# A change to a kernel

A Trainium2 kernel in raw Bass. Each change is traced through the code before it is run; then its result is given, and at the end why.

## The inputs

From the reference program:

~~~python
D_MODEL = 1024
BATCH = 1
SEQ = 256
DEPTH = 2
MEM_LEN = 256
HEAD_DIM = 64
SELF_WIDTH = 3 * D_MODEL // 4
N_MOBA_HEADS = SELF_WIDTH // HEAD_DIM
N_DIFF_HEADS = SELF_WIDTH // (2 * HEAD_DIM)
N_MEM_HEADS = 4
MEM_WIDTH = N_MEM_HEADS * HEAD_DIM
A_IN = 3 * SELF_WIDTH + MEM_WIDTH
B_IN = SELF_WIDTH + MEM_WIDTH
D_FF = 4 * D_MODEL
MOBA_BLOCK = 256
MOBA_TOPK = 3
Q_BLOCK = 128
MOBA_Q_CHUNK = 32
ROPE_THETA = 10000.0
EPS = 1e-6
NEG = -1e30
N_A_LAYERS = DEPTH // 2
N_B_LAYERS = DEPTH - N_A_LAYERS
DEPTH_2 = 1
CHUNK = 64
MIX_WIDTH = D_MODEL
A_WIDTH = MIX_WIDTH // 2
B_WIDTH = MIX_WIDTH - A_WIDTH
A_HEADS = A_WIDTH // HEAD_DIM
B_HEADS = B_WIDTH // HEAD_DIM
KV_LATENT = 128
IDX_HEADS = 4
IDX_DIM = 32
TOPK_MAX = 256
NUM_BUCKETS = 32
MAX_DISTANCE = 128
ROPE_BASE = 10000.0
RMS_EPS = 1e-6
GN_EPS = 1e-5
FFN_HIDDEN = ((-(-(8 * D_MODEL) // 3) + 255) // 256) * 256
IN_WIDTH = sum(IN_SIZES)
IN_OFFSETS = [int(o) for o in np.cumsum(IN_SIZES)[:-1]]
def setup_inputs(seed=0):
    out = dict(first_inputs(seed))
    for name, value in second_inputs(seed + 1).items():
        if name != "x":
            out[name + "_2"] = value
    return out
def setup_inputs(seed=0):
    import zlib
    import numpy as np
    out = dict(_drawn_inputs(seed))
    spreads = {}
    factors = {'a_lambda': 3.282,
     'a_mem_norm': 8.0,
     'kv_norm': 4.868,
     'b_norm_attn': 8.0,
     'b_mem_norm': 8.0,
     'q_norm_w_2': 8.0,
     'k_norm_w_2': 8.0,
     'kv_norm_w_2': 6.984,
     'rel_bias_2': 5.981,
     'ret_gn_w_2': 7.887,
     'ret_gn_b_2': 6.938,
     'norm2_w_2': 4.229}
    for name, (base, spread) in spreads.items():
        noise = np.random.default_rng([zlib.crc32(name.encode()), seed]).standard_normal(out[name].shape)
        drawn = base * np.exp(spread * noise) if base else spread * noise
        out[name] = __import__('jax').numpy.asarray(drawn.astype(out[name].dtype))
    for name, factor in factors.items():
        out[name] = (out[name] * factor).astype(out[name].dtype)
    return out
~~~

## The kernel

This version passes the check below. Parts that the changes do not touch are left out, as marked.

~~~python
from contextlib import ExitStack
import math
import numpy as np
import concourse.bass as bass
from concourse import mybir
F32 = mybir.dt.float32
F32R = mybir.dt.float32r
BF16 = mybir.dt.bfloat16
ACT = mybir.ActivationFunctionType
ALU = mybir.AluOpType
AX_X = mybir.AxisListType.X
P = 128
TOK = 256
NT = TOK // P
D = 1024
KT = D // P
DH = 64
# ... lines 18 to 28 left out
EPS = 1e-6
GN_EPS = 1e-5
# ... lines 31 to 39 left out
SCALE = DH ** -0.5
# ... lines 41 to 45 left out
def shape_tables():
    half = DH // 2
# ... lines 48 to 68 left out
def build(nc, A, out):
# ... lines 70 to 91 left out
    count.rstd, count.rope, count.exp, count.relu2, count.osq, count.ss = 0, 0, 0, 0, 0, 0
    count.decayed, count.w, count.dots = 0, 0, 0
    free = {}
    def add(kind):
        st = Step()
        st.kind = kind
        STEPS.append(st)
        return st
    ctx = ExitStack()
    with ctx:
        def sb(name, shape, dt=F32):
            return ctx.enter_context(nc.sbuf_tensor(name, shape, dt))
        def sem(name):
            return ctx.enter_context(nc.semaphore(name))
        raw = sb("raw", [P, RING, UK * COLS])
        whi = sb("whi", [P, RING, UK * COLS], F32R)
        wlo = sb("wlo", [P, RING, UK * COLS], F32R)
        x = sb("x", [P, NT, D])
        set_hi = [sb(f"set{i}_hi", [P, KT, TOK], F32R) for i in range(2)]
        set_lo = [sb(f"set{i}_lo", [P, KT, TOK], F32R) for i in range(2)]
        o_nat = sb("o_nat", [P, NT, D])
        zq = sb("zq", [P, 2, NT, COLS])
        rt = sb("rope_tmp", [P, 2, COLS])
        qk = sb("qk", [P, 24, TOK])
        v = sb("v", [P, NT, SELF])
        e = sb("e", [P, 2, COLS])
        wT = sb("wT", [P, 2, COLS])
        memkv = sb("memkv", [P, 2, COLS])
        rope1 = sb("rope1_sb", [P, NT, 4 * 32])
        rope2 = sb("rope2_sb", [P, NT, 4 * 32])
        ident = sb("ident", [P, P])
        identb = sb("identb", [P, P], BF16)
        cmask = sb("cmask", [P, P], BF16)
        flip = sb("flip", [P, P])
        tri = sb("tri", [P, P])
        gcol = sb("gcol", [P, len(GAINS) * KT])
        subln = sb("subln", [P, P])
        kvn = sb("kvn", [P, P])
        qkn = sb("qkn", [P, 2, DH])
        wukv = sb("wukv", [P, 2, DH])
        dec = sb("dec", [P, NT, 16])
# ... lines 133 to 139 stand in the diff
        hidden = zq[:, 0, :, :]
        zs = o_nat[:, 0, 0:2 * SMALL].rearrange("p (t n) -> p t n", t=2)
        sn = o_nat[:, 1, 0:768].rearrange("p (t b n) -> p t b n", t=2, b=3)
# ... lines 143 to 156 left out
        def col(n):
            ncol[0] += n
            assert ncol[0] <= STATS, ncol
            return stat[:, ncol[0] - n:ncol[0]]
        pb = lambda n: ctx.enter_context(nc.psum_tensor(n, [P, COLS], F32))
# ... lines 162 to 164 left out
        Ob = [pb(f"outp{i}") for i in range(2)]
# ... lines 166 to 171 left out
        mul_done = sem("mul_done")
# ... lines 173 to 182 left out
        osq_done = sem("osq_done")
        o_evac = sem("o_evac")
        resid_done = sem("resid_done")
        ss_done = sem("ss_done")
        rstd_done = sem("rstd_done")
# ... lines 188 to 196 left out
        qn_done = sem("qn_done")
        qsq_done = sem("qsq_done")
        decayed = sem("decayed")
        yc_done = sem("yc_done")
        ysq_done = sem("ysq_done")
# ... lines 202 to 209 stand in the diff
        consts_made = sem("consts_made")
        mem_landed, x_landed, consts_landed = sem("mem_landed"), sem("x_landed"), sem("consts_landed")
# ... lines 212 to 233 left out
        def evacuate(u, pieces, scale, slot=None, slot_free=None, silu=False):
            st = add("evacuate")
            st.u, st.pieces, st.scale, st.chunk = u, pieces, scale, count.chunk
# ... lines 237 to 251 left out
        LOW, HIGH, ALL = slice(0, DH), slice(DH, P), slice(0, P)
# ... lines 253 to 264 left out
        def o_use():
            n = count.o
            count.o += 1
            f = free["O", n % 2]
            free["O", n % 2] = (o_evac, n + 1)
            return n, f
        ITEMS = []
        def scores(kind, pair, t, q, k, need):
            it = Step()
            it.kind, it.pair, it.t, it.q, it.k, it.need = kind, pair, t, q, k, need
            it.n, it.buf, it.i, it.nm = P * (t + 1), len(ITEMS) % 2, len(ITEMS), col(2)
            it.rs, it.before = col(2), ITEMS[-2] if len(ITEMS) > 1 else None
# ... lines 277 to 283 stand in the diff
            ITEMS.append(it)
            st = add("scores")
# ... lines 286 to 296 left out
        def attend(it, vneed):
            it.o, it.o_free = o_use()
            it.vneed = vneed
            if it.kind == "diff":
                count.osq += 1
# ... lines 302 to 307 stand in the diff
            st.half, st.bank, st.u, st.scale, st.r = half, bank, u, scale, count.resid
            count.resid += 2
# ... lines 310 to 312 left out
        def statistics(src, ready, factor=None, kind="plain"):
            st = add("statistics")
            st.src, st.ready, st.n, st.ss, st.rs = src, ready, count.rstd, col(2), col(2)
            st.what, st.factor = kind, factor
            if kind == "final":
                st.ss2, st.r2 = col(2), col(2)
            st.sums = count.ss
            count.ss += 2 if kind == "final" else 1
            count.rstd += 2 if kind == "final" else 1
            st.n_done = count.rstd
# ... lines 323 to 327 left out
        st = add("setup")
        st.lam = col(5)
# ... lines 330 to 344 left out
        rs_mem = statistics(mem_nat, (mem_landed, 16))
        m1 = [turn_operand(mem_nat, h, [(g_at("a_mem_norm"), 1, UK * h)], (mem_landed, 16), None)[-1] for h in range(2)]
        rs_x = statistics(x, (x_landed, 16))
# ... lines 348 to 390 left out
        def diff_item(h, t):
            return scores("diff", h, t, h, qk[:, 16 + h, :], h_use[h // 2])
# ... lines 393 to 408 left out
        r2 = rope(0, 512, rope1)
# ... lines 410 to 413 left out
        h_use.append(turn_heads(zq[:, 0], [0, 1, 2, 3], qk_pieces(4), rope_ready(r2.rope))[-1])
# ... lines 415 to 424 left out
        def finish_attention(w, items, o_half, last_qset_unit, xset, gains, vneed, ready1=None):
            ua, ub, uc, ud = out_units(w)
            o1 = turn_operand(o_nat, 0, [(None, 0, 0)], (o_evac, o_half), 2 * last_qset_unit + 2)[-1]
            attend(items[0], vneed); attend(items[1], vneed)
            multiply(ua, 0, 0, o1, "P", True, False)
            mix(items[2]); mix(items[3]); turn_weights(items[2]); turn_weights(items[3])
            attend(items[2], vneed)
            o_all = attend(items[3], vneed)
            o2 = turn_operand(o_nat, 1, [(None, 0, UK)], ready1 or (o_evac, o_all), 2 * last_qset_unit + 2)[-1]
# ... lines 434 to 454 left out
        def mlp(w_up, w_down, hset, use0, r1, gain):
# ... lines 456 to 458 left out
            stt = statistics(x, (resid_done, r1.r + 2), kind="square")
# ... lines 460 to 470 left out
        def mlp_end(base, gains, scale):
# ... lines 472 to 474 left out
            r0 = residual(0, "S", ul, scale)
            multiply(ul + 1, uset, UK, count.t - 1, "O", False, True)
            a = turn_operand(x, 0, gains(0), (resid_done, r0.r + 2), 0)[-1]
            r1 = residual(1, "O", ul + 1, scale)
# ... lines 479 to 491 left out
        rs_b = statistics(x, (resid_done, r1.r + 2))
# ... lines 493 to 544 left out
        st = add("late_loads")
        st.o, st.e = count.o, ITEMS[-1].exp + 1
# ... lines 547 to 558 left out
        rs_2 = statistics(x, (resid_done, r1.r + 2), kind="final", factor=a1 + 1)
        mul_chunk_half(qa, 1, 0, xb)
        evacuate(qa[1], [((0, 512), lambda t: zq[:, 0, t, :])], rs_2, slot_free=zfree[0])
        qn = add("query_norm")
        qn.chunk, qn.ss = count.chunk, [col(8) for _ in range(2)]
        qn.rs = [col(8) for _ in range(2)]
        mul_chunk_half(sm, 0, 0, xb)
        qa_use = turn_heads(zq[:, 0], [0, 1, 2, 3], heads(0, 0, 4), lambda t: (qn_done, t + 1))[-1]
# ... lines 567 to 569 left out
        st = add("small_norm")
        st.chunk, st.ss = count.chunk, [col(1) for _ in range(2)]
        st.rs = [col(1) for _ in range(2)]
# ... lines 573 to 578 left out
        def index_scores(t):
# ... lines 580 to 583 left out
            st.m8, st.ind = col(8), col(4)
# ... lines 585 to 590 left out
        kava.use, kava.s, kava.ss, kava.rs = sn_use, s_use((kava_done, 1)), col(2), col(2)
# ... lines 592 to 594 left out
        st = add("shared_key_norm")
        st.st = kava
        st = add("select")
        st.st = i0
# ... lines 599 to 606 left out
        st = add("select")
        st.st = i1
# ... lines 609 to 614 left out
        st = add("gain_load")
        st.free = zfree[0]
# ... lines 617 to 622 left out
        st = add("bias_load")
        st.s = d[-1].s
# ... lines 625 to 645 left out
        o1 = turn_operand(o_nat, 0, [(None, 1, 0)], (o_evac, o_a), 0)[-1]
# ... lines 647 to 652 left out
        st = add("group_norm")
        st.ro, st.o_end, st.gate, st.mu = ro, ro[0][0] + 8, gate_ready, [col(8) for _ in range(2)]
        st.va, st.rs = [col(8) for _ in range(2)], [col(8) for _ in range(2)]
        o2 = turn_operand(o_nat, 1, [(None, 1, UK)], (ob_done, 2), 0)[-1]
# ... lines 657 to 668 left out
        def unit_fdown(j):
            return unit(A["w_down_2"][0], j * FCHUNK, [(0, D)], nk=2)
# ... lines 671 to 677 left out
        rs_f = statistics(x, (resid_done, r.r + 2))
        multiply(fbase + 1, 0, UK, use1, "P", False, True)
        st = add("ffn")
        st.base, st.uset, st.hset, st.t0, st.hi0 = fbase, 1, 0, count.t, count.hi
        st.relu0, st.rs = count.relu2, rs_f
        st.freed = {b: [free[b, t] for t in range(NT)] for b in "SO"}
        st = add("store")
        st.u, st.rs, st.r = len(UNITS) - 1, rs_f, count.resid
# ... lines 686 to 702 left out
        def _(sp):
            def load(u):
                if prev[u] is not None:
                    sp.wait_ge(hi_done, prev[u] + 1)
                    sp.wait_ge(lo_done, prev[u] + 1)
                dst = shaped(raw, u)
                for src, ks, cs in UNITS[u].parts:
                    sp.dma_start(dst[:, ks, cs], src).then_inc(landed[slot[u]], 16)
            def load_mlp(base, w_up, w_down):
                with sp.Fori(0, CHUNKS - 1) as j:
                    for c in range(4):
# ... lines 714 to 716 left out
                        dst = shaped(raw, u)
                        for i in range(2):
# ... lines 719 to 723 left out
                            sp.dma_start(dst[:, 2 * i:2 * i + 2, :], src.rearrange("(k p) n -> p k n", p=P))\
                              .then_inc(landed[slot[u]], 16)
            def load_ffn(base):
                with sp.Fori(1, FCHUNKS - 2) as j:
                    for c in range(3):
# ... lines 729 to 731 left out
                        dst = shaped(raw, u)
                        for i in range(2):
                            if c < 2:
                                wsrc = A[("w_gate_2", "w_up_2")[i]][0]
                                src = wsrc[c * UK * P:(c + 1) * UK * P, bass.ds(j * FCHUNK + FCHUNK, FCHUNK)]
                                d_ = dst[:, :, i * FCHUNK:(i + 1) * FCHUNK]
                            else:
                                src = A["w_down_2"][0][bass.ds(j * FCHUNK + i * P, P), :]
                                d_ = dst[:, i:i + 1, :]
# ... lines 741 to 760 left out
        def _(pool):
            chain = [0]
            def behind(ins):
# ... lines 764 to 769 stand in the diff
                    pool.wait_ge(chunk_evac, 2 * (st.chunk - 1) + t + 1)
                    if st.rope or t:
                        pool.wait_ge(rope_done, 2 * st.rope + t)
                    z = zq[:, st.slot, t, 0:st.n].rearrange("p (h d) -> p h d", d=DH)
                    zh = zq[:, st.slot, t, 0:st.n].rearrange("p (h x d) -> p h x d", x=2, d=DH // 2)
                    t1 = rt[:, 0, 0:st.n].rearrange("p (h d) -> p h d", d=DH)
                    t2 = rt[:, 1, 0:st.n].rearrange("p (h x d) -> p h x d", x=2, d=DH // 2)
                    cos = st.table[:, t, 0:64].unsqueeze(1).broadcast_to([P, nh, DH])
                    pool.tensor_tensor(t1, z, cos, ALU.mult)
                    for i in range(2):
                        sin = st.table[:, t, 64 + 32 * i:96 + 32 * i].unsqueeze(1).broadcast_to([P, nh, DH // 2])
                        last = pool.tensor_tensor(t2[:, :, i, :], zh[:, :, 1 - i, :], sin, ALU.mult)
                    behind(last)
                    pool.tensor_tensor(zq[:, st.slot, t, 0:st.n], rt[:, 0, 0:st.n], rt[:, 1, 0:st.n], ALU.add)\
                        .then_inc(rope_done, 1)
            for st in STEPS:
                if st.kind == "setup":
# ... lines 787 to 794 stand in the diff
                                       pattern=[[-1, P]], channel_multiplier=1).then_inc(consts_made, 1)
                    pool.affine_select(out=identb[:], in_=identb[:], compare_op=ALU.not_equal, fill=1.0, base=0,
# ... lines 797 to 804 left out
                    pool.wait_ge(bias_vec, 1)
                    pool.dma_start(bias_dram, biasvec).then_inc(bias_stored, 16)
# ... lines 807 to 812 stand in the diff
                elif st.kind == "query_norm":
# ... lines 814 to 826 stand in the diff
                        pool.wait_ge(*st.gate)
                        pool.wait_ge(gn_landed, 32)
                        behind(pool.tensor_tensor(y, y, gn[:, 0, :], ALU.mult))
                        behind(pool.tensor_tensor(y, y, gn[:, 1, :], ALU.add))
# ... lines 831 to 849 stand in the diff
                act.wait_ge(landed[slot[u]], 32 * fills[u])
                if prev[u] is not None:
# ... lines 852 to 887 left out
            def silu(st, multiplied):
                for t in range(NT):
                    act.wait_ge(mul_done, multiplied + (t + 1))
                    act.activation(zq[:, 1, t, 0:FCHUNK], Pb[t][:, 0:FCHUNK], ACT.Silu, scale=st.rs.rs[:, t:t + 1])\
# ... lines 892 to 894 left out
            for st in STEPS:
                if st.kind == "setup":
                    act.dma_start(mem_nat[:], A["mem"][0].rearrange("(t p) n -> p t n", p=P)).then_inc(mem_landed, 16)
                    for i, g in enumerate(GAINS):
                        g_ap = A[g] if len(A[g].shape) == 1 else A[g][0]
# ... lines 900 to 902 left out
                    def spread(dst, src):
                        act.dma_start(dst, src.partition_broadcast(P)).then_inc(consts_landed, 16)
                    spread(subln[:], A["a_subln"][0])
# ... lines 906 to 910 left out
                    for dst, name in ((rope1, "rope1"), (rope2, "rope2"), (dec, "decays")):
                        act.dma_start(dst[:], A[name].rearrange("(t p) n -> p t n", p=P)).then_inc(consts_landed, 16)
# ... lines 913 to 920 left out
                    act.activation(st.lam[:, 2:4], st.lam[:, 0:2], ACT.Exp).then_inc(lam_exp, 1)
                elif st.kind == "multiply":
                    split_hi(st.u + AHEAD)
                elif st.kind == "statistics":
# ... lines 925 to 937 stand in the diff
                        act.wait_ge(t_full, n + 1)
                        if st.set_free and b == 0:
                            act.wait_ge(mul_done, st.set_free)
                        for g, s, k0 in st.gains:
                            k = k0 + 2 * b
                            if g is None:
                                ins = act.activation(set_hi[s][:, k:k + 2, :], Tb[n % 2][:], ACT.Copy)
                            else:
                                kk = 4 * st.half + 2 * b
                                act.wait_ge(gain_cols, 2)
                                for i in range(2):
                                    ins = act.activation(set_hi[s][:, k + i, :], Tb[n % 2][:, i * TOK:(i + 1) * TOK],
                                                         ACT.Copy, scale=gcol[:, g + kk + i:g + kk + i + 1])
                        ins.then_inc(t_hi, 1)
                elif st.kind == "evacuate":
                    act.wait_ge(rstd_done, st.scale.n_done)
                    for t in range(NT):
# ... lines 955 to 957 left out
                        for i, ((a, b), dst) in enumerate(st.pieces):
                            ins = act.activation(dst(t), Pb[t][:, a:b], ACT.Silu if st.silu else ACT.Copy,
                                                 scale=st.scale.rs[:, t:t + 1])
                        ins.then_inc(chunk_evac, 1)
                elif st.kind == "scores":
# ... lines 963 to 968 left out
                    for c in range(2):
                        dst = e[:, it.buf, c * it.n:(c + 1) * it.n]
                        src = Sb[it.s % 2][:, c * it.n:(c + 1) * it.n]
                        ins = act.activation(dst, src, ACT.Exp, bias=it.nm[:, c:c + 1], scale=SCALE,
                                             accum_out=it.rs[:, c:c + 1])
                    ins.then_inc(exp_done, 1)
                elif st.kind == "attend":
# ... lines 976 to 984 stand in the diff
                    act.dma_start(btoep, biases(0)).then_inc(late_landed, 16)
# ... lines 986 to 992 left out
                elif st.kind == "index_scores":
                    for b in range(4 // st.per):
# ... lines 995 to 997 left out
                            act.wait_ge(dots_used, 1)
# ... lines 999 to 1016 stand in the diff
                    for t in range(NT):
                        act.activation(sn[:, t, 1, 0:DH], Sb[s % 2][:, t * P:t * P + DH], ACT.Copy)
                        ins = act.activation(v[:, t, 512:512 + DH], Sb[s % 2][:, t * P + DH:t * P + P], ACT.Copy)
# ... lines 1020 to 1030 left out
                elif st.kind == "ffn":
                    act.wait_ge(rstd_done, st.rs.n_done)
# ... lines 1033 to 1039 left out
        def _(pe):
            def wait(pair):
                if pair is not None:
                    pe.wait_ge(*pair)
# ... lines 1044 to 1054 left out
            banks = {"P": Pb, "S": Sb, "O": Ob}
# ... lines 1056 to 1120 left out
            for st in STEPS:
# ... lines 1122 to 1152 left out
                elif st.kind == "scores":
# ... lines 1154 to 1156 left out
                    if it.kind == "idx":
                        pe.wait_ge(sel_done, it.t + 1)
                        pe.wait_ge(late_landed, 32 if it.pair < 2 else 48)
                    S = Sb[it.s % 2]
                    for c in range(2):
# ... lines 1162 to 1164 left out
                        if it.kind == "idx":
                            c0 = P - P * it.t
                            pe.matmul(S[:, o:o + it.n], flip[:], btoep[:, 2 * it.pair % 4 + c, c0:c0 + it.n],
# ... lines 1168 to 1173 left out
                elif st.kind == "turn_weights":
                    it = st.it
                    if it.kind == "diff":
# ... lines 1177 to 1180 left out
                    nb = it.n // P * (1 if it.kind == "diff" else 2)
# ... lines 1182 to 1185 left out
                elif st.kind == "attend":
# ... lines 1187 to 1191 left out
                    O = Ob[it.o % 2]
                    for c in range(1 if it.kind == "diff" else 2):
                        for k in range(nk):
                            b = c * nk + k
                            wt = wT[:, it.buf, b * P:(b + 1) * P]
                            h = 2 * it.pair + c
                            dst = O[:, c * DH:(c + 1) * DH]
                            if it.kind == "diff":
                                val, dst = v[:, k, it.pair * P:(it.pair + 1) * P], O[:, 0:P]
                            elif it.kind == "mem":
                                val = memkv[:, 1, k * 256 + h * DH:k * 256 + (h + 1) * DH]
                            elif it.kind == "causal":
                                val = v[:, k, h * DH:(h + 1) * DH]
                            else:
                                val = v[:, k, 512:512 + DH]
                            ins = pe.matmul(dst, wt, val, start=k == 0, stop=k == nk - 1)
# ... lines 1208 to 1239 left out
                elif st.kind == "retention_out":
                    pe.wait_ge(*st.need)
                    pe.wait_ge(decayed, st.st.d0 + 2)
                    for t in range(NT):
# ... lines 1244 to 1246 left out
                        for c in range(2):
                            h = 2 * st.p + c
                            for a in range(t + 1):
                                n = TOK - a * P
                                wt = e[:, a, c * n + (t - a) * P:c * n + (t - a + 1) * P]
                                ins = pe.matmul(Ob[o % 2][:, h * DH:(h + 1) * DH], wt, v[:, a, h * DH:(h + 1) * DH],
# ... lines 1253 to 1265 left out
        def _(dve):
            chain = [0]
            def behind(ins):
                chain[0] += 1
                ins.then_inc(dve_chain, 1)
                dve.wait_ge(dve_chain, chain[0])
            def split_lo(u, hi=None):
                if u >= N_UNITS:
# ... lines 1274 to 1288 stand in the diff
                    dve.tensor_tensor(hidden[:, t, :], hidden[:, t, :], Pb[t][:], ALU.mult).then_inc(relu2_done, 1)
            def gated(st, j):
# ... lines 1291 to 1318 left out
            bank_of = {"P": Pb, "S": Sb, "O": Ob}
            heads_view = lambda ap, n=8: ap.rearrange("p (h d) -> p h d", h=n)
            spread = lambda ap, n: ap.unsqueeze(2).broadcast_to([P, ap.shape[1], n])
            for st in STEPS:
                if st.kind == "setup":
                    lam = st.lam
                    dve.wait_ge(consts_landed, CONSTS)
                    behind(dve.tensor_tensor(lamprod, lamrow[:, :, 0, :], lamrow[:, :, 1, :], ALU.mult))
                    dve.tensor_reduce(lam[:, 0:2], lamprod, AX_X, ALU.add).then_inc(lam_sum, 1)
                    dve.tensor_scalar(subln[:], subln[:], 1.0 - LAM_INIT, None, ALU.mult)
                    behind(dve.tensor_tensor(qkn[:, 0, :], qkn[:, 0, :], qkn[:, 1, :], ALU.mult))
# ... lines 1330 to 1348 left out
                elif st.kind == "turn_operand":
                    for b in range(2):
                        n = st.use[b]
                        dve.wait_ge(t_hi, st.hi + b + 1)
                        for g, s, k0 in st.gains:
                            k = k0 + 2 * b
                            T = Tb[n % 2][:].rearrange("p (k n) -> p k n", k=2)
                            if g is None:
# ... lines 1357 to 1365 left out
                elif st.kind == "turn_heads":
                    for t in range(NT):
                        n = st.use[t]
                        dve.wait_ge(t_full, n + 1)
                        T = Tb[n % 2][:].rearrange("p (b n) -> p b n", b=4)
                        for ps, bs, dst in st.pieces:
# ... lines 1372 to 1394 stand in the diff
                    S = Sb[it.s % 2][:, 0:2 * it.n].rearrange("p (c n) -> p c n", c=2)
                    behind(dve.tensor_reduce(it.nm, S, AX_X, ALU.max))
                    dve.tensor_scalar(it.nm, it.nm, -SCALE, None, ALU.mult)\
                       .then_inc(nmax_done, 1)
                elif st.kind == "mix":
                    it = st.it
                    dve.wait_ge(exp_done, it.exp + 1)
                    ins = dve.reciprocal(it.rs, it.rs)
                    if it.kind == "diff":
                        behind(ins)
                        behind(dve.tensor_tensor(it.rs[:, 1:2], it.rs[:, 1:2], lam[:, 4:5], ALU.mult))
                        e0, e1 = e[:, it.buf, 0:it.n], e[:, it.buf, it.n:2 * it.n]
                        behind(dve.tensor_scalar(e1, e1, it.rs[:, 1:2], None, ALU.mult))
                        ins = dve.scalar_tensor_tensor(out=e0, in0=e0, scalar=it.rs[:, 0:1], in1=e1,
                                                       op0=ALU.mult, op1=ALU.subtract)
                    ins.then_inc(w_done, 1)
                elif st.kind == "turn_weights":
# ... lines 1412 to 1415 left out
                    m = it.n * (1 if it.kind == "diff" else 2)
                    dve.tensor_copy(wT[:, it.buf, 0:m], Tb[it.use % 2][:, 0:m]).then_inc(t_evac, 1)
                elif st.kind == "attend":
                    it = st.it
# ... lines 1420 to 1434 stand in the diff
                        xs = x[:, t, st.half * COLS:(st.half + 1) * COLS]
                        if st.scale is None:
                            ins = dve.tensor_tensor(xs, xs, bank_of[st.bank][t][:], ALU.add)
                        else:
                            ins = dve.scalar_tensor_tensor(out=xs, in0=bank_of[st.bank][t][:],
                                                           scalar=st.scale.rs[:, t:t + 1], in1=xs,
# ... lines 1441 to 1448 left out
                elif st.kind == "query_norm":
                    dve.wait_ge(heads_zeroed, 2)
# ... lines 1451 to 1457 stand in the diff
                    for t in range(NT):
                        dve.wait_ge(chunk_evac, 2 * (st.chunk - 1) + t + 1)
# ... lines 1460 to 1466 stand in the diff
                        dve.tensor_copy(sn[:, t, 1, :].rearrange("p (r d) -> p r d", r=4),
                                        z[:, 2 * P:2 * P + 32].unsqueeze(1).broadcast_to([P, 4, 32])).then_inc(sn_done, 1)
                elif st.kind == "shared_key_norm":
                    kv = st.st
                    dve.wait_ge(kava_done, 1)
                    for t in range(NT):
# ... lines 1473 to 1479 stand in the diff
                                                           op0=ALU.mult, op1=ALU.mult)
                        ins.then_inc(ka_done, 1)
                elif st.kind == "select":
                    ix = st.st
                    t, n = ix.t, ix.n
                    behind(dve.tensor_scalar(ix.ind, zs[:, t, 2 * P + 32:SMALL], IDX_W_SCALE, None, ALU.mult))
                    dve.wait_ge(dots_done, ix.dots + len(ix.banks))
                    sc = score[:, 0:n]
                    behind(dve.tensor_scalar(sc, relu_dots[:, 0, 0:n], ix.ind[:, 0:1], None, ALU.mult))
                    for h in range(1, 4):
                        ins = dve.scalar_tensor_tensor(out=sc, in0=relu_dots[:, h, 0:n], scalar=ix.ind[:, h:h + 1],
                                                       in1=sc, op0=ALU.mult, op1=ALU.add)
                        if h < 3:
                            behind(ins)
                    ins.then_inc(dots_used, 1)
                    dve.wait_ge(dots_used, t + 1)
                    behind(dve.memset(score[0:DH, n - DH:n], BELOW))
                    src = sc
                    for r in range(TOPK // MAX8):
                        dst = work[r % 2][:, 0:n]
                        behind(dve.max(ix.m8, src))
                        behind(dve.match_replace(dst, ix.m8, src, TAKEN))
                        src = dst
                    dve.tensor_scalar(selmask[:, t, 0:n], src, TAKEN, NEG, ALU.not_equal, ALU.mult)\
                       .then_inc(sel_done, 1)
                elif st.kind == "retention_scores":
                    for a, (s, _) in enumerate(st.banks):
                        dve.wait_ge(s_full, s + 1)
                        n = TOK - a * P
                        if st.first:
                            dve.wait_ge(t_full, ITEMS[-1].use + 1)
                        else:
                            dve.wait_ge(o_full, st.o_before)
                        for c in range(2):
                            h = 2 * st.p + c
                            o = c * n
                            dst, src = e[:, a, o:o + n], Sb[s % 2][:, o:o + n]
                            ins = dve.scalar_tensor_tensor(out=dst[:, 0:P], in0=src[:, 0:P],
                                                           scalar=dec[:, a, 8 + h:9 + h], in1=tri[:], op0=ALU.mult,
                                                           op1=ALU.mult)
                            if n > P:
                                ins = dve.tensor_scalar(dst[:, P:n], src[:, P:n], dec[:, a, 8 + h:9 + h], None,
                                                        ALU.mult)
                        ins.then_inc(decayed, 1)
                elif st.kind == "group_norm":
                    for t in range(NT):
                        dve.wait_ge(o_full, st.o_end - 1 + t)
                        y = heads_view(o_nat[:, t, 512:1024])
                        o = st.ro[t][0]
                        dve.tensor_tensor(y, heads_view(Ob[o % 2][:]), spread(dec[:, t, 0:8], DH), ALU.mult)\
                           .then_inc(o_evac, 1)
                        dve.wait_ge(o_evac, o + 1)
                        behind(dve.tensor_reduce(st.mu[t], y, AX_X, ALU.add))
                        behind(dve.tensor_scalar(st.mu[t], st.mu[t], 1.0 / DH, None, ALU.mult))
                        dve.tensor_tensor(y, y, spread(st.mu[t], DH), ALU.subtract).then_inc(yc_done, 1)
                    for t in range(NT):
# ... lines 1536 to 1542 stand in the diff
                    ffn_chunk(st, 0, 0)
                    with dve.Fori(1, FCHUNKS - 2) as j:
                        ffn_chunk(st, j, 1)
                    ffn_chunk(st, FCHUNKS - 2, FCHUNKS - 2)
                    hidden_lo(st, FCHUNKS - 1, 0, 1)
                elif st.kind == "store":
                    for i, (c, t) in enumerate((c, t) for c in range(2) for t in range(NT)):
                        dve.wait_ge(mul_done, 2 * st.u + i + 1)
                        xs = x[:, t, c * COLS:(c + 1) * COLS]
                        dve.scalar_tensor_tensor(out=xs, in0=bank_of["SO"[c]][t][:], scalar=st.rs.rs[:, t:t + 1],
                                                 in1=xs, op0=ALU.mult, op1=ALU.add).then_inc(resid_done, 1)
def kernel(**inputs):
# ... lines 1555 to 1558 left out
    for name, a in [*inputs.items(), *shape_tables().items()]:
        a = np.ascontiguousarray(a)
        arrays[f"in_{name}"] = a
        aps[name] = nc.dram_tensor(f"in_{name}", a.shape, mybir.dt.from_np(a.dtype), kind="ExternalInput").ap()
    out = nc.dram_tensor("out_0", (1, TOK, D), F32, kind="ExternalOutput").ap()
    build(nc, aps, out)
    return run_bass_kernel_spmd(nc, [arrays], core_ids=[0]).results[0]["out_0"]
~~~

## The check

Each version is built for the chip and then run in the instruction-level simulator with its race detector on. The run must end, and the outputs must be finite and agree with the reference within bounds. A version can fail by a data race, a semaphore race, a deadlock, NaN or inf, wrong values, a read of memory that it has not written, or a refusal by the build. The simulator fills memory that was never written with NaN and refuses most reads of bytes that still belong to an earlier tile.

## Change 1, to the kernel above

~~~diff
--- before.py
+++ after.py
@@ -133,7 +133,7 @@
         selmask = sb("selmask", [P, NT, TOK], BF16)
         stat = sb("stat", [P, STATS])
         newton = sb("newton", [P, 2, 8])
-        epsc = sb("epsc", [P, 2])
+        minus_half = sb("minus_half", [P, 8])
         junk1 = sb("junk1", [P, P], BF16)
         rel8 = sb("rel8", [32, 8])
         mem_nat = o_nat
@@ -202,8 +202,8 @@
         yn_done = sem("yn_done")
         ob_done = sem("ob_done")
         sum_done = sem("sum_done")
-        guess_done = sem("guess_done")
-        act_chain = sem("act_chain")
+        inverse_done = sem("inverse_done")
+        x_normed = sem("x_normed")
         dve_chain = sem("dve_chain")
         pool_chain = sem("pool_chain")
         heads_zeroed = sem("heads_zeroed")
@@ -277,7 +277,8 @@
             if kind == "mem":
                 it.n = TOK
             if kind == "diff":
-                it.oss, it.ors = col(1), col(1)
+                both = (col(2), col(2)) if t == 0 else ITEMS[-1].both
+                it.both, it.oss, it.ors = both, both[0][:, t:t + 1], both[1][:, t:t + 1]
             it.exp = count.exp
             count.exp += 1
             it.s, it.s_free = s_use((exp_done, it.exp + 1))
@@ -302,6 +303,10 @@
                 it.osq = count.osq
             st = add("attend")
             st.it = it
+            if it.kind == "diff" and it.t == 1:
+                st = add("diff_norm")
+                st.items = [ITEMS[it.i - 1], it]
+                st.oss, st.ors = it.both
             return it.o + 1
         def residual(half, bank, u, scale):
             st = add("residual")
@@ -764,6 +769,20 @@
                 chain[0] += 1
                 ins.then_inc(pool_chain, 1)
                 pool.wait_ge(pool_chain, chain[0])
+            def inverse_rms(dst, ss, n, eps=EPS):
+                width = dst.shape[1]
+                var, r2 = newton[:, 0, 0:width], newton[:, 1, 0:width]
+                behind(pool.tensor_scalar(var, ss, 1.0 / n, eps, ALU.mult, ALU.add))
+                behind(pool.tensor_tensor(dst, var, minus_half[:, 0:width], ALU.pow))
+                behind(pool.tensor_tensor(r2, dst, dst, ALU.mult))
+                behind(pool.tensor_tensor(r2, r2, var, ALU.mult))
+                behind(pool.tensor_scalar(r2, r2, -0.5, 1.5, ALU.mult, ALU.add))
+                return pool.tensor_tensor(dst, dst, r2, ALU.mult)
+            sums = [0]
+            def inverse_of_sums(dst, ss, n, eps=EPS):
+                sums[0] += 1
+                pool.wait_ge(sum_done, sums[0])
+                inverse_rms(dst, ss, n, eps).then_inc(inverse_done, 1)
             def do_rope(st):
                 nh = st.n // DH
                 for t in range(NT):
@@ -787,8 +806,7 @@
                     pool.memset(ident[:], 0.0)
                     pool.memset(tri[:], 1.0)
                     pool.memset(flip[:], 0.0)
-                    pool.memset(epsc[:, 0:1], EPS)
-                    pool.memset(epsc[:, 1:2], GN_EPS)
+                    pool.memset(minus_half[:], -0.5)
                     pool.memset(identb[:], 0.0)
                     behind(pool.memset(cmask[:], 0.0))
                     pool.affine_select(out=ident[:], in_=ident[:], compare_op=ALU.not_equal, fill=1.0, base=0,
@@ -807,6 +825,20 @@
                     pool.wait_ge(lam_done, 1)
                 elif st.kind == "rope":
                     do_rope(st)
+                elif st.kind == "statistics":
+                    pool.wait_ge(ss_done, st.sums + 1)
+                    ins = inverse_rms(st.rs, st.ss, D)
+                    if st.what == "square":
+                        behind(ins)
+                        ins = pool.tensor_tensor(st.rs, st.rs, st.rs, ALU.mult)
+                    ins.then_inc(rstd_done, 1)
+                    if st.what == "final":
+                        pool.wait_ge(ss_done, st.sums + 2)
+                        behind(inverse_rms(st.r2, st.ss2, D))
+                        pool.tensor_tensor(st.rs, st.rs, st.r2, ALU.mult).then_inc(rstd_done, 1)
+                elif st.kind == "diff_norm":
+                    pool.wait_ge(osq_done, st.items[1].osq)
+                    inverse_rms(st.ors, st.oss, P).then_inc(inverse_done, 1)
                 elif st.kind == "late_loads":
                     pool.wait_ge(o_evac, st.o)
                     pool.memset(qk[:, 0:16, :], 0.0).then_inc(heads_zeroed, 1)
@@ -814,13 +846,21 @@
                     for t in range(NT):
                         pool.wait_ge(chunk_evac, 2 * (st.chunk - 1) + t + 1)
                         pool.tensor_tensor(rt[:, t, :], zq[:, 0, t, :], zq[:, 0, t, :], ALU.mult).then_inc(qsq_done, 1)
+                    for t in range(NT):
+                        inverse_of_sums(st.rs[t], st.ss[t], DH)
                 elif st.kind == "small_norm":
-                    pool.wait_ge(qn_done, 2)
+                    for t in range(NT):
+                        inverse_of_sums(st.rs[t], st.ss[t], P)
+                elif st.kind == "shared_key_norm":
+                    for t in range(NT):
+                        inverse_of_sums(st.st.rs[:, t:t + 1], st.st.ss[:, t:t + 1], DH)
                 elif st.kind == "group_norm":
                     for t in range(NT):
                         pool.wait_ge(yc_done, t + 1)
                         y = o_nat[:, t, 512:1024]
                         pool.tensor_tensor(rt[:, t, :], y, y, ALU.mult).then_inc(ysq_done, 1)
+                    for t in range(NT):
+                        inverse_of_sums(st.rs[t], st.va[t], DH, GN_EPS)
                     for t in range(NT):
                         y = o_nat[:, t, 512:1024]
                         pool.wait_ge(yn_done, t + 1)
@@ -831,19 +871,6 @@
                         pool.tensor_tensor(y, y, zq[:, 1, t, :], ALU.mult).then_inc(ob_done, 1)
         @block.scalar
         def _(act):
-            chain = [0]
-            sums = [0]
-            def behind(ins):
-                chain[0] += 1
-                ins.then_inc(act_chain, 1)
-                act.wait_ge(act_chain, chain[0])
-            def guess_inverse_rms(dst, ss, n, eps=0):
-                behind(act.activation(dst, ss, ACT.Ln, scale=1.0 / n, bias=epsc[:, eps:eps + 1]))
-                act.activation(dst, dst, ACT.Exp, scale=-0.5).then_inc(guess_done, 1)
-            def guess_from_vector(dst, ss, n, eps=0):
-                sums[0] += 1
-                act.wait_ge(sum_done, sums[0])
-                guess_inverse_rms(dst, ss, n, eps)
             def split_hi(u):
                 if u >= N_UNITS:
                     return
@@ -925,13 +952,10 @@
                     act.wait_ge(*st.ready)
                     for r, ss in enumerate([st.ss, st.ss2] if st.what == "final" else [st.ss]):
                         if r:
-                            act.wait_ge(rstd_done, st.n + 1)
+                            act.wait_ge(x_normed, 1)
                         for t in range(NT):
                             ins = act.activation(junk[:, t, :], st.src[:, t, :], ACT.Square, accum_out=ss[:, t:t + 1])
                         ins.then_inc(ss_done, 1)
-                        if st.what != "square":
-                            act.wait_ge(ss_done, st.sums + r + 1)
-                            guess_inverse_rms(st.r2 if r else st.rs, ss, D)
                 elif st.kind == "turn_operand":
                     for b in range(2):
                         n = st.use[b]
@@ -976,9 +1000,9 @@
                     it = st.it
                     if it.kind == "diff":
                         act.wait_ge(o_full, it.o + 1)
+                        if it.osq > 1:
+                            act.wait_ge(osq_done, it.osq - 1)
                         act.activation(junk1[:], Ob[it.o % 2][:, 0:P], ACT.Square, accum_out=it.oss).then_inc(osq_done, 1)
-                        act.wait_ge(osq_done, it.osq)
-                        guess_inverse_rms(it.ors, it.oss, P)
                 elif st.kind == "late_loads":
                     act.wait_ge(o_evac, st.o)
                     act.dma_start(fgb, A["final_norm"].partition_broadcast(P)).then_inc(late_landed, 16)
@@ -999,18 +1023,6 @@
                         act.activation(relu_dots[:, b * st.per:(b + 1) * st.per, 0:st.n],
                                        Sb[s % 2][:, 0:st.per * st.n].rearrange("p (h n) -> p h n", h=st.per),
                                        ACT.Relu, scale=IDX_SCALE).then_inc(dots_done, 1)
-                elif st.kind == "query_norm":
-                    for t in range(NT):
-                        guess_from_vector(st.rs[t], st.ss[t], DH)
-                elif st.kind == "small_norm":
-                    for t in range(NT):
-                        guess_from_vector(st.rs[t], st.ss[t], P)
-                elif st.kind == "shared_key_norm":
-                    for t in range(NT):
-                        guess_from_vector(st.st.rs[:, t:t + 1], st.st.ss[:, t:t + 1], DH)
-                elif st.kind == "group_norm":
-                    for t in range(NT):
-                        guess_from_vector(st.rs[t], st.va[t], DH, eps=1)
                 elif st.kind == "shared_kv":
                     s = st.s[0]
                     act.wait_ge(s_full, s + 1)
@@ -1274,15 +1286,10 @@
                     return
                 dve.wait_ge(hi_done, u + 1 if hi is None else hi)
                 dve.tensor_tensor(shaped(wlo, u), shaped(raw, u), shaped(whi, u), ALU.subtract).then_inc(lo_done, 1)
-            guesses = [0]
-            def inverse_rms(dst, ss, n, eps=EPS):
-                var, sq = newton[:, 0, 0:dst.shape[1]], newton[:, 1, 0:dst.shape[1]]
-                guesses[0] += 1
-                dve.wait_ge(guess_done, guesses[0])
-                dve.tensor_scalar(var, ss, 1.0 / n, eps, ALU.mult, ALU.add)
-                behind(dve.tensor_tensor(sq, dst, dst, ALU.mult))
-                behind(dve.scalar_tensor_tensor(out=sq, in0=sq, scalar=-0.5, in1=var, op0=ALU.mult, op1=ALU.mult))
-                return dve.scalar_tensor_tensor(out=dst, in0=sq, scalar=1.5, in1=dst, op0=ALU.add, op1=ALU.mult)
+            inverses = [0]
+            def wait_inverse():
+                inverses[0] += 1
+                dve.wait_ge(inverse_done, inverses[0])
             def relu2(st, j):
                 for t in range(NT):
                     dve.wait_ge(relu_done, j * 2 + (st.relu0 + t + 1))
@@ -1372,23 +1379,14 @@
                             ins = dve.tensor_copy(dst(t), T[ps, bs, :])
                         ins.then_inc(t_evac, 1)
                 elif st.kind == "statistics":
-                    if st.what == "plain":
-                        inverse_rms(st.rs, st.ss, D).then_inc(rstd_done, 1)
-                    elif st.what == "square":
-                        dve.wait_ge(ss_done, st.sums + 1)
-                        behind(dve.tensor_scalar(st.rs, st.ss, 1.0 / D, EPS, ALU.mult, ALU.add))
-                        dve.reciprocal(st.rs, st.rs).then_inc(rstd_done, 1)
-                    else:
-                        behind(inverse_rms(st.rs, st.ss, D))
+                    if st.what == "final":
                         dve.wait_ge(late_landed, 32)
                         dve.wait_ge(t_full, st.factor)
+                        dve.wait_ge(rstd_done, st.n + 1)
                         for t in range(NT):
                             ins = dve.scalar_tensor_tensor(out=x[:, t, :], in0=x[:, t, :], scalar=st.rs[:, t:t + 1],
                                                            in1=fgb, op0=ALU.mult, op1=ALU.mult)
-                        ins.then_inc(rstd_done, 1)
-                        behind(inverse_rms(st.r2, st.ss2, D))
-                        dve.tensor_tensor(st.rs, st.rs, st.r2, ALU.mult).then_inc(rstd_done, 1)
-                    dve.wait_ge(rstd_done, st.n_done)
+                        ins.then_inc(x_normed, 1)
                 elif st.kind == "scores":
                     it = st.it
                     dve.wait_ge(s_full, it.s + 1)
@@ -1420,15 +1418,17 @@
                     O = Ob[it.o % 2][:, 0:P]
                     at = it.pair * P + (SELF if it.kind == "mem" else 0)
                     dst = o_nat[:, it.t, at:at + P]
-                    if it.kind == "diff":
-                        behind(inverse_rms(it.ors, it.oss, P))
-                        dve.scalar_tensor_tensor(out=dst, in0=O, scalar=it.ors, in1=subln[:], op0=ALU.mult,
-                                                 op1=ALU.mult).then_inc(o_evac, 1)
-                    else:
+                    if it.kind != "diff":
                         dve.wait_ge(o_full, it.o + 1)
                         dve.wait_ge(w_done, it.w)
                         dve.tensor_tensor(heads_view(dst, 2), heads_view(O, 2), spread(it.rs, DH), ALU.mult)\
                            .then_inc(o_evac, 1)
+                elif st.kind == "diff_norm":
+                    wait_inverse()
+                    for it in st.items:
+                        dve.scalar_tensor_tensor(out=o_nat[:, it.t, it.pair * P:(it.pair + 1) * P],
+                                                 in0=Ob[it.o % 2][:, 0:P], scalar=it.ors, in1=subln[:],
+                                                 op0=ALU.mult, op1=ALU.mult).then_inc(o_evac, 1)
                 elif st.kind == "residual":
                     for t in range(NT):
                         dve.wait_ge(mul_done, 2 * st.u + t + 1)
@@ -1451,7 +1451,7 @@
                     for t in range(NT):
                         dve.wait_ge(qsq_done, t + 1)
                         dve.tensor_reduce(st.ss[t], heads_view(rt[:, t, :]), AX_X, ALU.add).then_inc(sum_done, 1)
-                        behind(inverse_rms(st.rs[t], st.ss[t], DH))
+                        wait_inverse()
                         z = heads_view(zq[:, 0, t, :])
                         dve.tensor_tensor(z, z, spread(st.rs[t], DH), ALU.mult).then_inc(qn_done, 1)
                 elif st.kind == "small_norm":
@@ -1460,7 +1460,7 @@
                         z = zs[:, t, :]
                         dve.tensor_tensor_reduce(sn[:, t, 2, :], z[:, 0:P], z[:, 0:P], 1.0, 0.0, ALU.mult,
                                                  ALU.add, st.ss[t]).then_inc(sum_done, 1)
-                        behind(inverse_rms(st.rs[t], st.ss[t], P))
+                        wait_inverse()
                         dve.scalar_tensor_tensor(out=sn[:, t, 2, :], in0=z[:, 0:P], scalar=st.rs[t], in1=kvn[:],
                                                  op0=ALU.mult, op1=ALU.mult)
                         dve.tensor_copy(sn[:, t, 0, :], z[:, P:2 * P])
@@ -1473,7 +1473,7 @@
                         ka = sn[:, t, 1, 0:DH]
                         dve.tensor_tensor_reduce(sn[:, t, 2, 0:DH], ka, ka, 1.0, 0.0, ALU.mult, ALU.add,
                                                  kv.ss[:, t:t + 1]).then_inc(sum_done, 1)
-                        behind(inverse_rms(kv.rs[:, t:t + 1], kv.ss[:, t:t + 1], DH))
+                        wait_inverse()
                         for c in range(2):
                             ins = dve.scalar_tensor_tensor(out=sn[:, t, 0, c * DH:(c + 1) * DH], in0=ka,
                                                            scalar=kv.rs[:, t:t + 1], in1=qkn[:, 0, :],
@@ -1536,7 +1536,7 @@
                         dve.wait_ge(ysq_done, t + 1)
                         y = heads_view(o_nat[:, t, 512:1024])
                         dve.tensor_reduce(st.va[t], heads_view(rt[:, t, :]), AX_X, ALU.add).then_inc(sum_done, 1)
-                        behind(inverse_rms(st.rs[t], st.va[t], DH, eps=GN_EPS))
+                        wait_inverse()
                         dve.tensor_tensor(y, y, spread(st.rs[t], DH), ALU.mult).then_inc(yn_done, 1)
                 elif st.kind == "ffn":
                     gated(st, 0)
~~~

### Trace

1. Hunks in order.
 - `epsc` becomes `minus_half` [P,8]; `guess_done` and `act_chain` become `inverse_done` and `x_normed`.
 - Diff items share paired columns `it.both`; a `diff_norm` step follows the t=1 attend.
 - Pool gains `inverse_rms` (with `newton`, `minus_half`, `ALU.pow`) and branches for statistics, diff_norm, query_norm, small_norm, shared_key_norm and group_norm. `pool.wait_ge(qn_done, 2)` goes.
 - ACT loses every Ln/Exp guess, and waits `x_normed` in the final statistics.
 - DVE loses its Newton code and, in statistics, the waits on `ss_done` (square) and `rstd_done` (all kinds). It gains `wait_inverse` and `diff_norm`.

2. `minus_half`: who writes it before the first read? `pool.memset(minus_half[:], -0.5)` stands before `behind(pool.memset(cmask[:], 0.0))`. Each Q7 core takes instructions in order over its own partitions, and the chain wait follows a later memset. `ident` is ordered the same way before its `affine_select`. The widest slice is [P,8], for the heads. The bytes are ready.

3. Arithmetic: var = ss/n + eps, dst = var^-0.5, r2 = dst²·var, then r2 = 1.5 − 0.5·r2, dst·r2. That is one Newton step. For "square", rs·rs gives 1/var, as the old reciprocal did. Operands are SBUF fp32, so GpSimd never touches PSUM. The Trainium skill does not say whether `pow` is accepted as a tensor_tensor operation there; no printed line speaks against it.

4. Does `newton` conflict between calls? Only Pool touches it now. The last instruction of a call reads r2 and dst; the next call writes r2 after two chained waits on later Pool instructions, each covering the same partitions. In query_norm call t=1 also waits `sum_done` 2, which DVE sends after `inverse_done` 7. This closes.

5. Diff columns: t=0 allocates two col(2), and t=1 takes `ITEMS[-1].both`, before its own append. The total stays four columns per pair, so `STATS` is unaffected. The calls that order diff items are partly left out.

6. Diff norm, first pair, o=4 and 5: ACT squares bank 0 (`osq_done` 1), waits 1, squares bank 1 (`osq_done` 2). Pool waits `st.items[1].osq` = 2 and raises `inverse_done` to 1. DVE waits 1 and evacuates both banks, so `o_evac` becomes 6. The second pair needs o_evac ≥ 5 and 6 through `o_use`: both met. Could PE stick between t=0 and t=1? Only if an "O" use falls between them; those calls are left out, and nothing printed places one there. DVE's read of PSUM follows PE through `o_full`, ACT, `osq_done`, Pool, `inverse_done`.

7. Inverse counts: diff pairs raise one each, then query 2, small 2, shared key 2, group 2. DVE calls `wait_inverse` once for each, in STEPS order. `sum_done` counts on Pool run in the same sequence as the DVE increments. No count is off.

8. The removed `qn_done` wait on Pool protected `rt`. DVE's reads of `rt` in query_norm raise `sum_done`, which Pool awaits in `inverse_of_sums` before it can write `rt` again. Closed.

9. Final statistics: Pool raises `rstd_done` to n+1; DVE waits `st.n + 1`, scales x, raises `x_normed`; ACT squares again and raises `ss_done`; Pool waits `st.sums + 2`, then rewrites rs. DVE's reads of rs are therefore finished. `rstd_done` reaches n+2 and evacuate waits `n_done`. No cycle.

10. Who else reads a statistics result on DVE? Formerly DVE wrote `st.rs` itself and closed with `dve.wait_ge(rstd_done, st.n_done)`. Now Pool writes it. The readers on DVE are `residual` with a scale, and `store`.

11. `store`: rs_f. ACT has `act.wait_ge(rstd_done, st.rs.n_done)` at the ffn head before its silu writes, whose results flow into the gated product, PE and `mul_done`. DVE's read is thus ordered through ACT and PE.

12. `residual` with scale: `stt = statistics(x, (resid_done, r1.r + 2), kind="square")` in mlp, and `residual(0, "S", ul, scale)` in mlp_end. The squared inverse exists because relu²(r·h) = r²·relu²(h), so the factor can be left to the residual. On DVE the branch reads `dve.wait_ge(mul_done, 2 * st.u + t + 1)`, then at once `scalar=st.scale.rs[:, t:t + 1]`. No `rstd_done` wait stands there.

13. Is there an indirect path from Pool's `ins.then_inc(rstd_done, 1)` to that read? ACT's square branch ends at `ss_done`, and only `r` > 0 waits for `x_normed`. `evacuate` waits `rstd_done`, but the next evacuation belongs to the layer after the MLP. Pool has no printed branch for the MLP, so it signals nothing more before the next rope or diff_norm. DVE's own square branch is now empty: `if st.what == "final":` skips it. `mul_done` comes from PE, fed by the relu products on ACT and DVE; the body on ACT is left out. By the algebra in step 12 the relu does not need rs, so that chain has no use for `rstd_done`.

14. With real order: Pool's seven small instructions finish long before the many MLP matmuls, so the values would be right in practice. A timing margin is not a semaphore, though. Engines are ordered only by semaphores, and a Pool write of `st.rs` against a DVE read of `st.scale.rs` has none on the printed path. With the race detector on, that is two accesses nothing orders.

15. Other effects of the dropped DVE waits: ACT's Square reads of x against residual's writes of x. ACT issues the Square before its MLP relu work, and its strict FIFO with later completions feeds PE and `mul_done`. That remains ordered. `mem_nat = o_nat` is likewise followed by evacuations and exps on ACT before DVE writes `o_nat`.

16. Weighing: arithmetic, counts and the diff pairing hold. The one open access is the scaled residual after the square statistics, whose order was carried by the deleted `dve.wait_ge(rstd_done, st.n_done)`. An unseen MLP wait could still close it, as could the unsettled `pow` rule decide otherwise. The forecast is a data race on the rs columns between Pool and DVE at the first MLP residual.

Verdict before the run: it fails with a data race (chance of passing: 34 in 100).

### Result

The version failed with a data race.

~~~text
RaceCondition: Single-core race (core 0)
READ(stat) without proper synchronization with prior op WRITE(stat) which is Pool instruction #97, but this READ is only synchronized with Pool instructions through #90.
Prior Instruction I-674 :  PL TensorTensor wait:S[pool_chain]>=53 out=[dt.float32@stat_set+103:[[340, 128], [1, 2]]] in=[dt.float32@stat_set+103:[[340, 128], [1, 2]], dt.float32@stat_set+103:[[340, 128], [1, 2]]] op=AluOpType.mult  update:S[rstd_done]++1
Current Instruction I-5977 : DVE TensorScalarPtr wait:S[mul_done]>=97 out=[dt.float32@x_set:[[2048, 128], [1, 512]]] in=[dt.float32@score0_set:[[512, 128], [1, 512]], dt.float32@stat_set+103:[[340, 128], [1, 1]], dt.float32@x_set:[[2048, 128], [1, 512]]] op0=AluOpType.mult reverse0=False op1=AluOpType.add reverse1=False apply_transpose=False is_tensor_scalar_addr=False is_scalar_tensor_tensor=True is_tensor_tensor_scan=False negate_second_output=False  update:S[resid_done]++1
~~~

## Trying a fix

Steps 12 to 14 found it. Pool #97 is the squaring of `st.rs` with `rstd_done`; I-5977 is DVE's scaled residual, reading column 103 after only `mul_done` >= 97. Pool is ordered through #90; `inverse_rms` plus the squaring make #91 to #97. A `rstd_done` wait must precede that read.

~~~diff
--- before.py
+++ after.py
@@ -1437,4 +1437,5 @@
                             ins = dve.tensor_tensor(xs, xs, bank_of[st.bank][t][:], ALU.add)
                         else:
+                            dve.wait_ge(rstd_done, st.scale.n_done)
                             ins = dve.scalar_tensor_tensor(out=xs, in0=bank_of[st.bank][t][:],
                                                            scalar=st.scale.rs[:, t:t + 1], in1=xs,
~~~

`st.scale.n_done` is the count that the squaring raises, so both halves and both token tiles of every scaled residual now follow it. Pool needs only `ss_done` from ACT's earlier Square, so no cycle appears. `store` stays ordered through ACT's wait at the ffn head and `mul_done`. The remaining risk is a later fault in the second layer, which this race kept from running, or a left-out reader of a statistic. Chance of passing: 80 in 100.

The patched version passed the check.

The run confirms that the one added wait closes the fault and that no second fault stops the check; the patched version was not run on a chip. It cures the fault and keeps the inverse on Pool. Only a scaled residual gets the added wait, where the value is needed. "Pool needs only `ss_done`" is not exact: `behind` also waits on `pool_chain`, which Pool itself raises. `store` needs no mending, since its order runs through ACT.

## Why change 1 failed

The deciding rule, from the Trainium skill's architecture overview, is that engines run in parallel and are ordered only through semaphores. Before the change DVE computed `st.rs` itself and closed the step with `dve.wait_ge(rstd_done, st.n_done)`, so the residual needed no wait of its own. On a chip the order is equally absent, though a whole MLP likely separates the two accesses. Whether stale scales would appear is not run.

The trace in hindsight. Steps 12 and 13 decided it. Step 14's "seven small instructions" agrees with the message. One clause of step 13 is false: Pool does signal before the next rope or diff_norm, because the next statistics step raises `rstd_done` from Pool. That step waits for `resid_done` of the MLP's residuals, so it cannot order the scaled read and the step's finding stands.

Step 6 (other "O" uses), step 13 (MLP bodies and later evacuations) and step 15 (the relu work) rest partly on left-out lines. The message settles step 13, since no hidden path ordered the pair. Step 11 closes `store` through the ffn wait on ACT, partly through unseen lines; the patched version passed with `store` unchanged, which bears it out in the simulator. The doubt in step 3 about `ALU.pow` on Pool is settled for the build and simulator, since the patched version passed; its acceptance on a chip is not run.

To carry over. When a computation moves from one engine to another, list every later access to its result, above all those on the old engine, and check that each is still ordered with the new producer, either by a wait of its own on the producer's semaphore or through a chain of waits on other engines, as `store` is. A wait deleted with the old code may have ordered reads far away, as in the scaled residual.
